# A change to a kernel

A Trainium2 kernel in raw Bass. Each change is traced through the code before it is run; then its result is given, and at the end why.

## The inputs

From the reference program:

~~~python
D_MODEL = 2048
BATCH = 1
SEQ = 256
DEPTH = 2
N_MEM = 256
EPS = 1e-6
N_EVEN = (DEPTH + 1) // 2
N_ODD = DEPTH // 2
SB_HEADS = 4
SB_HEAD_DIM = 256
SB_WIDTH = SB_HEADS * SB_HEAD_DIM
SB_BLOCK = 128
SB_MASK_VALUE = -1e4
POOL_WINDOWS = (2, 4, 8, 16)
POOL_GROUPS = len(POOL_WINDOWS)
POOL_WIDTH = D_MODEL - SB_WIDTH
POOL_GROUP_DIM = POOL_WIDTH // POOL_GROUPS
EVEN_IN = 3 * SB_WIDTH + POOL_WIDTH
GLA_HEADS = 4
GLA_KEY_DIM = D_MODEL // 2
GLA_VAL_DIM = D_MODEL
GLA_HK = GLA_KEY_DIM // GLA_HEADS
GLA_HV = GLA_VAL_DIM // GLA_HEADS
GLA_GATE_RANK = 16
GLA_GATE_NORMALIZER = 16.0
GLA_CHUNK = 64
ODD_IN = 2 * GLA_KEY_DIM + 2 * GLA_VAL_DIM + GLA_GATE_RANK
X_HEADS = 4
X_HEAD_DIM = D_MODEL // X_HEADS
D_FF = -(-8 * D_MODEL // (3 * 256)) * 256
kernel_name = "stickbreak_pool_gla_hybrid_trunk"
F32 = jnp.float32
_drawn_inputs = setup_inputs
def setup_inputs(seed: int = 0) -> dict:
    key = jax.random.key(seed)
    ks = jax.random.split(key, 20)
    def nrm(k, shape, fan_in):
        return jax.random.normal(k, shape, F32) * (fan_in ** -0.5)
    D = D_MODEL
    return {
        "x": jax.random.normal(ks[0], (BATCH, SEQ, D), F32),
        "mem": jax.random.normal(ks[1], (BATCH, N_MEM, D), F32),
        "norms": 1.0 + 0.1 * jax.random.normal(ks[2], (DEPTH, 6, D), F32),
        "mem_norm": 1.0 + 0.1 * jax.random.normal(ks[3], (D,), F32),
        "even_w_in": nrm(ks[4], (N_EVEN, D, EVEN_IN), D),
        "pool_w": nrm(ks[5], (N_EVEN, POOL_GROUPS, POOL_GROUP_DIM, POOL_GROUP_DIM), POOL_GROUP_DIM),
        "pool_scale": 1.0 + 0.1 * jax.random.normal(ks[6], (N_EVEN, POOL_WIDTH), F32),
        "even_w_out": nrm(ks[7], (N_EVEN, D, D), D),
        "odd_w_in": nrm(ks[8], (N_ODD, D, ODD_IN), D),
        "gla_gate_w": nrm(ks[9], (N_ODD, GLA_GATE_RANK, GLA_KEY_DIM), GLA_GATE_RANK),
        "gla_gate_b": 0.1 * jax.random.normal(ks[10], (N_ODD, GLA_KEY_DIM), F32),
        "gla_gnorm": 1.0 + 0.1 * jax.random.normal(ks[11], (N_ODD, GLA_HV), F32),
        "odd_w_out": nrm(ks[12], (N_ODD, GLA_VAL_DIM, D), GLA_VAL_DIM),
        "xattn_wq": nrm(ks[13], (DEPTH, D, D), D),
        "xattn_wk": nrm(ks[14], (DEPTH, D, D), D),
        "xattn_wv": nrm(ks[15], (DEPTH, D, D), D),
        "xattn_wo": nrm(ks[16], (DEPTH, D, D), D),
        "ffn_w_gate": nrm(ks[17], (DEPTH, D, D_FF), D),
        "ffn_w_up": nrm(ks[18], (DEPTH, D, D_FF), D),
        "ffn_w_down": nrm(ks[19], (DEPTH, D_FF, D), D_FF),
    }
def setup_inputs(seed=0):
    import zlib
    import numpy as np
    out = dict(_drawn_inputs(seed))
    spreads = {}
    factors = {}
    for name, (base, spread) in spreads.items():
        noise = np.random.default_rng([zlib.crc32(name.encode()), seed]).standard_normal(out[name].shape)
        drawn = base * np.exp(spread * noise) if base else spread * noise
        out[name] = __import__('jax').numpy.asarray(drawn.astype(out[name].dtype))
    for name, factor in factors.items():
        out[name] = (out[name] * factor).astype(out[name].dtype)
    return out
~~~

## The kernel

This version passes the check below. Parts that the changes do not touch are left out, as marked.

~~~python
from collections import namedtuple
from contextlib import ExitStack
import concourse.bass as bass
from concourse import mybir
F32 = mybir.dt.float32
F32R = mybir.dt.float32r
ALU = mybir.AluOpType
ACT = mybir.ActivationFunctionType
AX_X = mybir.AxisListType.X
P = 128
NB = 512
EPS = 1e-6
# ... lines 13 to 21 left out
def build(nc, x, mem, norms, mem_norm, even_w_in, pool_w, pool_scale, even_w_out, odd_w_in, gate_w,
          gate_b, gnorm, odd_w_out, wq, wk, wv, wo, w_gate, w_up, w_down, out):
    T, D = x.shape
    MT = T // P
    KT = D // P
    FF = w_gate.shape[2]
    FT = FF // P
    LAYERS = norms.shape[0]
    SBH, SBD = 4, 256
    SBW = SBH * SBD
    GH, GK, GV, CH = 4, 256, 512, 64
    NCH = T // CH
    RANK = gate_w.shape[0]
    XH, XD = 4, D // 4
    assert (T, D, MT, KT, LAYERS) == (256, 2048, 2, 16, 2) and FF % NB == 0
    plan = {}
    at = {"c": 0, "n": 0, "g": 0, "a": 0, "u": 0, "r": 0, "rf": 0}
    slot_free = []
    STRIPS = FF // NB
    def stage(name, seven=(), rounds=0, rows=0, taken=True, uses=0):
        pl = plan[name] = dict(at, strips=[])
        for summed in seven:
            st = Strip(at["c"], at["n"], at["g"] if summed else None, at["a"], at["u"])
            pl["strips"].append(st)
            for k in range(8):
                if summed and k == B11:
                    slot_free.append((1, 4 * st.g + 4))
                else:
                    chunk = {B12: 4, B22: 5, B21: 6}.get(k, k + 3) if summed else k
                    slot_free.append((0, 2 * (st.c + chunk + 1)))
            at["c"] += SUMMED if summed else 8
            at["n"] += 8
            at["g"] += 1 if summed else 0
            at["a"] += 2
            at["u"] += 1
        for k in range(rows):
            slot_free.append((0, 2 * (at["c"] + k + 1)))
        at["c"] += rows
        at["n"] += rows
        at["u"] += 1 if rows else 0
        at["u"] += uses
        at["r"] += (rounds if taken else 0) + (1 if rows else 0)
        at["rf"] += rounds
    stage("vec", rounds=1)
    stage("mem_norm", rounds=2)
    for l in range(LAYERS):
        stage(f"mk{l}", (l > 0, True), rounds=2)
        stage(f"mv{l}", (True, True))
    for l in range(LAYERS):
        stage(f"pre_mix{l}", rounds=2)
        if l == 0:
            stage("sb_qk", (False, True), rounds=2)
            stage("sb_z", rounds=1)
            stage("sb_vu", (True, True))
            stage("sb_sum", rounds=1)
            stage("sb_pv", rounds=1)
            stage("pool_mean", rounds=1)
            stage("pool_map", rounds=1)
        else:
            stage("gla_qk", (False, True), rounds=1)
            stage("gla_a", rounds=1)
# ... lines 83 to 89 stand in the diff
            stage("gla_t", rounds=2)
        stage(f"mix_out{l}", (False, False))
        stage(f"pre_x{l}", rounds=2)
        stage(f"xq{l}", (False, True), rounds=2)
        stage(f"x_s{l}", rounds=1)
        stage(f"x_pt{l}", rounds=1)
        stage(f"x_pv{l}", uses=2)
        stage(f"x_out{l}", (False, False))
        stage(f"pre_ff{l}", rounds=2)
        stage(f"gu{l}", (False,) + (True,) * (STRIPS - 1), rounds=STRIPS, taken=False)
        stage(f"down{l}", rows=FT)
    TURNS = ["pre_x0", "pre_ff0", "pre_mix1", "pre_x1", "pre_ff1"]
    NORMS = [f"{n}{l}" for l in range(LAYERS) for n in ("pre_mix", "pre_x", "pre_ff")]
    POSTS = [f"{n}{l}" for l in range(LAYERS) for n in ("mix_out", "x_out", "down")]
    SUM_STAGES = ["mk0", "sb_qk", "xq0", "gu0", "gla_qk", "xq1", "gu1"]
    def turn_counts(name, i):
        pl, k = (plan["gla_qk_end"], 0) if name == "gla_qk" and i else (plan[name], i)
        return pl["r"] + k, pl["rf"] + k
    def roots_until(pre):
        return 2 if pre == "mem_norm" else 4 + 4 * (TURNS.index(pre) + 1)
    def strip_of(name, i=0):
        return plan[name]["strips"][i]
    def sums_used(name, i):
        return strip_of(name, i).c + 6 + W_SLOTS
    def cut(w, s):
        return w.rearrange("(s k p) n -> s p k n", s=4, p=P)[s]
    with ExitStack() as ctx:
        cursor = [(nc.sbuf_base + 31) // 32 * 32]
        def place(name, shape, dt, offset):
            return nc.alloc_sbuf_tensor_at(name, [P] + shape, dt, offset=offset)
        def sb(name, shape, dt=F32):
            size = 4
            for n in shape:
                size *= n
            t = place(name, shape, dt, cursor[0])
            cursor[0] += (size + 31) // 32 * 32
            return t
        def sem(name):
            return ctx.enter_context(nc.semaphore(name))
        KB = 1024
        wide = [sb(f"wide{k}", [CHUNK]) for k in range(WIDE)]
        w_hi = sb("w_hi", [W_SLOTS, CHUNK], F32R)
        w_sum = place("w_sum", [W_SLOTS, CHUNK], F32, cursor[0])
        w_lo = sb("w_lo", [W_SLOTS, CHUNK], F32R)
        xres_at = cursor[0]
        xres = sb("xres", [MT, D])
        act_hi = sb("act_hi", [KT, T], F32R)
        act_lo = sb("act_lo", [KT, T], F32R)
        stage_at = cursor[0]
        nat = sb("nat", [2, MT, NB])
        area = cursor[0]
        cursor[0] += 56 * KB
        pre_gain = place("pre_gain", [D], F32, stage_at)
        gain = place("gain", [D], F32, area + 48 * KB)
        gate_raw = place("gate_raw", [GH * GK], F32, area + 40 * KB)
        gate_st = place("gate_st", [GH * GK], F32R, area + 44 * KB)
        a_st = place("a_st", [T], F32R, area + 27 * KB)
        a_nat = place("a_nat", [MT, 3 * 32], F32, area + 28 * KB)
        gw_raw = place("gw_raw", [KT, RANK], F32, area + 24 * KB)
# ... lines 149 to 169 left out
        gv = place("gv", [MT, D], F32, area + 16 * KB)
# ... lines 171 to 183 left out
        KEPT = ("gu0", "gla_qk", "gu1")
        def sums_of(name):
            return token_sums["v" if name[:2] == "xq" else "kept" if name in KEPT else "x"]
        q_sb = place("q_sb", [NB], F32, area + 44 * KB)
        p5_sb = place("p5_sb", [NB], F32, area + 46 * KB)
# ... lines 189 to 199 left out
        rst, rst_mem = rst_both[:, 0, :], rst_both[:, 1, :]
# ... lines 201 to 213 left out
        ps = ctx.enter_context(nc.psum_tensor("ps", [P, 8, NB], F32))
# ... lines 215 to 314 left out
        def _(sp):
# ... lines 316 to 329 left out
            def strip(st, w0, col0, w1, col1):
# ... lines 331 to 333 left out
                for k, (q, s) in enumerate(order):
                    w, col = ((w0, col0), (w1, col1))[q]
                    load(st.n + k, cut(w, s)[:, :, col:col + NB])
            def strips(name, w, col0=0):
                for i, st in enumerate(plan[name]["strips"]):
                    col = col0 + i * 2 * NB
                    strip(st, w, col, w, col + NB)
            for b in range(4):
                cols = slice(b * NB, (b + 1) * NB)
# ... lines 343 to 346 left out
            for l in range(LAYERS):
# ... lines 348 to 351 left out
                else:
                    strips("gla_qk", odd_w_in)
                    strips("gla_v", odd_w_in, 2 * GH * GK)
# ... lines 355 to 358 left out
                for i, st in enumerate(plan[f"gu{l}"]["strips"]):
                    strip(st, w_gate[l], i * NB, w_up[l], i * NB)
# ... lines 361 to 369 left out
        def _(pool):
# ... lines 371 to 392 left out
            def turn_roots():
                roots([0, 1])
                roots([0, 1], rst)
# ... lines 396 to 435 left out
            for l in range(LAYERS):
# ... lines 437 to 472 left out
                if l < LAYERS - 1:
# ... lines 474 to 477 left out
                    roots([0, 1], rst)
# ... lines 479 to 488 left out
        def _(act):
# ... lines 490 to 509 left out
            def lead(st, before_1=nothing, before_3=nothing, before_2=nothing):
                if st.g is None:
                    split(st, 0)
                    before_1()
                    split(st, 1)
                    split(st, 2)
                    before_3()
                    split(st, 3)
                    return
                hi(st.c, landed(st.n + B11))
                before_1()
                act.wait_ge(add_done, 4 * st.g + 1)
                hi(st.c + 1, w_sum[:, (st.c + 1) % W_SLOTS, :])
                before_2()
                act.wait_ge(add_done, 4 * st.g + 3)
                hi(st.c + 2, wide[(st.n + B11) % WIDE][:])
                before_3()
                hi(st.c + 3, landed(st.n + B21))
# ... lines 528 to 609 left out
            def transposed(name, dst, nxt, before_5=nothing, second=nothing, scale=None, pre=None, at_lead=nothing,
# ... lines 611 to 615 left out
                for i, st in enumerate(pl["strips"]):
# ... lines 617 to 627 left out
                    if st.g is None:
                        rest8(st, before_5, lambda: (first_use(), take_both(st, 0, reuse(0), scale)()))
                        lead(nx, lambda: (take_t(0)(), at_lead()), take_both(st, 1, reuse(1), scale),
                             lambda: token_hi(name))
                    else:
                        rest11(st, nat[:, 1, 0, :], nat[:, 1, 1, :], reuse(1), before_5, before_9, scale, at_end)
                        lead(nx, lambda: (left_banks(st, (nat[:, 0, 0, :], nat[:, 0, 1, :]), free=reuse(0),
# ... lines 635 to 639 left out
            def natural(st, dst, col, nxt, before_5=nothing, before_1=nothing, before_9=nothing, at_end=nothing,
                        scale=None, before_3=nothing, before_7=nothing):
                left, right = slice(col, col + NB), slice(col + NB, col + 2 * NB)
                if st.g is None:
                    rest8(st, before_5, lambda: (take_m0(st, 0, dst[:, 0, left], scale)(), before_7()))
                    lead(nxt, before_1, take_m0(st, 1, dst[:, 0, right], scale))
                    return
                rest11(st, dst[:, 0, right], dst[:, 1, right], (), before_5, before_9, scale)
                at_end()
                lead(nxt, lambda: left_banks(st, (dst[:, 0, left], dst[:, 1, left]), scale=scale), before_3)
# ... lines 650 to 657 left out
            def square_parts(m, last, junk=y):
                for b, n, done in last:
                    act.wait_ge(*done)
                    nc.scalar.activation(junk[:, m, n * NB:(n + 1) * NB], ps[:, b, :], ACT.Square,
# ... lines 662 to 680 left out
            def output(name, st_next, nxt):
                st, st1 = plan[name]["strips"]
                rest8(st)
                lead(st1, lambda: (square_banks([(0, 0)], 0), square_banks([(1, 0)], 1)),
# ... lines 685 to 725 left out
            for l in range(LAYERS):
# ... lines 727 to 738 left out
                natural(mv[0], vx, 0, mv[1], take_k, scale=rst_mem)
# ... lines 740 to 742 left out
                natural(mv[1], vx, 2 * NB, strip_of("mk1" if l == 0 else "sb_qk"), store_k, scale=rst_mem,
                        before_3=round_x if l else nothing)
# ... lines 745 to 747 left out
            for l in range(LAYERS):
                if l == 0:
# ... lines 750 to 766 left out
                    natural(vu_strips[0], vu, 0, vu_strips[1], take_k, before_9=scores, at_end=soft_plus)
# ... lines 768 to 770 left out
                    natural(vu_strips[1], vu, 2 * NB, strip_of("mix_out0"), before_9=weights)
# ... lines 772 to 780 left out
                else:
# ... lines 782 to 803 left out
                    v_strips, r_strips = plan["gla_v"]["strips"], plan["gla_r"]["strips"]
                    take_k = transposed("gla_qk", qk, v_strips[0], late, scale=rst, pre="pre_mix1", at_lead=gate_rank,
# ... lines 806 to 818 left out
                    natural(v_strips[0], gv, 0, v_strips[1], take_k, exp_state, scale=rst, before_7=exp_chunks)
                    natural(v_strips[1], gv, 2 * NB, r_strips[0], exp_query, scale=rst)
# ... lines 821 to 830 left out
                    r0, r1 = r_strips
                    rest11(r0, gr[:, 0, NB:2 * NB], gr[:, 1, NB:2 * NB], scale=rst)
                    lead(r1, lambda: left_banks(r0, [gr[:, m, 0:NB] for m in range(MT)], ACT.Silu, scale=rst))
                    for m in range(MT):
                        act.wait_ge(bank_free[2 + m], r0.u + 2)
                        nc.scalar.activation(gr[:, m, NB:2 * NB], gr[:, m, NB:2 * NB], ACT.Silu).then_inc(r_done, 1)
# ... lines 837 to 844 left out
                    def silu_r(q, m):
# ... lines 846 to 849 left out
                        col = (2 + q) * NB
                        nc.scalar.activation(gr[:, m, col:col + NB], ps[:, 2 * q + m, :], ACT.Silu,
                                             scale=by_token(rst, m)).then_inc(bank_free[2 * q + m], 1)
# ... lines 853 to 890 left out
                def silu(i):
                    for m in range(MT):
# ... lines 893 to 902 left out
                        nc.scalar.activation(nat[:, 1, m, :], ps[:, m, :], ACT.Silu, scale=by_token(rst, m))\
# ... lines 904 to 910 left out
                lead(gu[1], before_2=lambda: token_hi(f"gu{l}"))
                for i in range(1, STRIPS):
# ... lines 913 to 915 left out
                    if i < STRIPS - 1:
                        lead(gu[i + 1], lambda: silu(i))
# ... lines 918 to 935 left out
                if more:
                    late = turn(strip_of("gla_qk"), last, f"pre_mix{l + 1}")
# ... lines 938 to 941 left out
        def _(dve):
# ... lines 943 to 966 left out
            def lead(st, before_1=nothing, before_3=nothing, before_2=nothing):
                if st.g is None:
                    split(st, 0)
                    before_1()
                    split(st, 1)
                    split(st, 2)
                    before_3()
                    split(st, 3)
                    return
                c, g = st.c, st.g
                b11, b12, b22, b21 = (src_of(st.n + k) for k in range(4))
                lo(c, b11)
                before_1()
                loaded(st.n + B11)
                loaded(st.n + B12)
                dve.wait_ge(w_used, c + 2)
                add(w_sum[:, (c + 1) % W_SLOTS, :], b11, b12)
                loaded(st.n + B22)
                dve.wait_ge(add_done, 4 * g + 1)
                add(b12, b22, b12)
                dve.wait_ge(add_done, 4 * g + 2)
                add(b11, b12, b11)
                before_2()
                lo(c + 1, w_sum[:, (c + 1) % W_SLOTS, :])
                lo(c + 2, b11)
                before_3()
                lo(c + 3, b21)
# ... lines 994 to 1076 left out
            def take_m1(st, q, dst, scale=None):
                def run():
                    dve.wait_ge(w_used, st.c + 4 * q + 4 + W_SLOTS)
                    src = ps[:, 2 * q + 1, :]
                    ins = nc.vector.tensor_copy(dst, src) if scale is None else \
                        nc.vector.tensor_scalar(dst, src, scale[:, 1:2], None, ALU.mult)
                    ins.then_inc(bank_free[2 * q + 1], 1)
                return run
            def transposed(name, dst, nxt, before_6=nothing, second=nothing, scale=None, at_lead=nothing,
                           before_7=nothing, before_9=nothing):
                pl, before_5 = plan[name], before_6
                for i, st in enumerate(pl["strips"]):
# ... lines 1089 to 1097 left out
                    if st.g is None:
                        first_sums, other_sums = token_adds(name)
                        rest8(st, nothing, other_sums, lambda: (first_sums(), before_6()))
                        lead(nx, lambda: (take_t(0)(), at_lead()), before_2=lambda: token_lo(name))
                    else:
                        rest11(st, before_5, before_7, before_9)
                        lead(nx, nothing, lambda: (right_banks(st, (nat[:, 1, 0, :], nat[:, 1, 1, :]), scale),
# ... lines 1105 to 1108 left out
            def natural(st, dst, col, nxt, before_5=nothing, before_7=nothing, before_1=nothing, at_end=nothing,
                        scale=None, before_3=nothing):
                right = slice(col + NB, col + 2 * NB)
                if st.g is None:
                    rest8(st, before_5, take_m1(st, 0, dst[:, 1, col:col + NB], scale))
                    lead(nxt, before_1, take_m1(st, 1, dst[:, 1, right], scale))
                    at_end()
                    return
                rest11(st, before_5, before_7)
                lead(nxt, before_1, lambda: (before_3(), right_banks(st, (dst[:, 0, right], dst[:, 1, right]), scale)))
            def scaled_y(b, m, n):
                cols = slice(n * NB, (n + 1) * NB)
                return nc.vector.tensor_tensor(y[:, m, cols], ps[:, b, :], gain[:, cols], ALU.mult)
            def scaled_h(b, m, n):
                cols = slice(n * NB, (n + 1) * NB)
# ... lines 1124 to 1195 left out
            def output(name, st_next, nxt, x_ready=()):
# ... lines 1197 to 1218 left out
                lead(second, scale(0, 0), scale(0, 1))
# ... lines 1220 to 1275 left out
            for l in range(LAYERS):
# ... lines 1277 to 1286 left out
                natural(mv[0], vx, 0, mv[1], take_k, nothing if l else x_normed(0), scale=rst_mem)
                natural(mv[1], vx, 2 * NB, strip_of("mk1" if l == 0 else "sb_qk"), nothing,
                        nothing if l else x_normed(1), scale=rst_mem,
                        before_3=(lambda: rest_transposes("pre_mix0", 0)) if l else nothing)
            for l in range(LAYERS):
                if l == 0:
# ... lines 1293 to 1305 left out
                    natural(vu_strips[0], vu, 0, vu_strips[1], take_k, band_less_one, soft_plus)
# ... lines 1307 to 1313 left out
                    natural(vu_strips[1], vu, 2 * NB, strip_of("mix_out0"), log_weights)
# ... lines 1315 to 1322 left out
                else:
# ... lines 1324 to 1330 left out
                    def rank_natural():
                        for m in range(MT):
                            dve.wait_ge(work_full[WORK + m], plan["gla_a"]["rf"] + 1)
                            nc.vector.tensor_scalar(
                                a_nat[:, m, :].rearrange("p (r j) -> p r j", r=3)[:, :, 0:RANK],
                                ps[:, WORK + m, 0:RANK].unsqueeze(1).broadcast_to([P, 3, RANK]), rst[:, m:m + 1], None,
                                ALU.mult).then_inc(bank_free[WORK + m], 1)
                    def rank_lo():
                        dve.wait_ge(a_done, 1)
                        then(nc.vector.tensor_tensor(a_st[32:48, :], ps[32:48, 4, 0:T], a_st[32:48, :].bitcast(F32),
                                                     ALU.subtract))
                        dve.sem_inc(a_done, 1)
                        dve.sem_inc(bank_free[4], 1)
                    v_strips, r_strips = plan["gla_v"]["strips"], plan["gla_r"]["strips"]
                    take_k = transposed("gla_qk", qk, v_strips[0], late, scale=rst, at_lead=gate_rank,
                                        before_7=rank_natural, before_9=rank_lo)
                    def gate_sum():
                        dve.wait_ge(l_gate, 1)
                        then(nc.vector.tensor_tensor(gate_u[:], gate_u[:], gb[:].rearrange("p k c t -> p k (c t)"),
                                                     ALU.add))
                    def scans(ts):
                        dve.wait_ge(pool_step, 3)
                        for t in ts:
                            ins = nc.vector.tensor_tensor_scan(
                                gb[:, t, :, :].rearrange("p c t -> p (c t)"), scan_m[:].rearrange("p c t -> p (c t)"),
                                gate_u[:, t, :], 0.0, ALU.mult, ALU.add)
                        then(ins)
                    def fours(tns):
                        return tns[:].rearrange("p k c t -> p (k c) t")
                    bc = lambda col: fours(gb)[:, :, col:col + 1].broadcast_to([P, 8 * NCH, CH])
                    def centred():
                        nc.vector.tensor_tensor(fours(gla_e), fours(gb), bc(CH // 2), ALU.subtract)\
                            .then_inc(gate_done, 1)
                    qt = qk[:, 0:8, :].rearrange("p k t -> p (k t)")
                    kt_ = qk[:, 8:16, :].rearrange("p k t -> p (k t)")
                    flat = lambda tns: tns[:].rearrange("p k c t -> p (k c t)")
                    def state_gates():
                        dve.wait_ge(e_done, 1)
                        nc.vector.tensor_tensor(fours(gla_e), bc(CH - 1), fours(gb), ALU.subtract)\
                            .then_inc(e_used, 1)
                    def chunk_forms():
                        nc.vector.scalar_tensor_tensor(out=flat(qi), in0=flat(qi), scalar=GK ** -0.5, in1=qt,
                                                       op0=ALU.mult, op1=ALU.mult)
                        nc.vector.tensor_tensor(flat(ki), flat(ki), kt_, ALU.mult)
                    def state_keys():
                        dve.wait_ge(e_done, 3)
                        nc.vector.tensor_tensor(kt_, kt_, flat(gla_e), ALU.mult).then_inc(e_used, 1)
                    def state_queries():
                        dve.wait_ge(e_done, 4)
                        then(nc.vector.scalar_tensor_tensor(out=qt, in0=flat(gla_e), scalar=GK ** -0.5, in1=qt,
                                                            op0=ALU.mult, op1=ALU.mult))
                    def decayed_queries():
                        then(nc.vector.tensor_tensor(dec3[:].unsqueeze(2), dec[:, :, 1:2], dec[:, :, 2:3],
                                                     ALU.mult))
                        q4 = qk[:, 0:8, :].rearrange("p k (c t) -> p k c t", t=CH)
                        for j, (cq, d) in enumerate(((2, dec[:, :, 1:2]), (3, dec[:, :, 2:3]),
                                                     (3, dec3[:].unsqueeze(2)))):
                            ins = nc.vector.tensor_tensor(qd[:, j, :, :], q4[:, :, cq, :],
                                                          d.broadcast_to([P, 8, CH]), ALU.mult)
                        ins.then_inc(e_used, 1)
                    v0 = v_strips[0]
                    gate_sum()
                    rest8(v0, lambda: (take_k(), scans(range(4))), take_m1(v0, 0, gv[:, 1, 0:NB], rst),
# ... lines 1394 to 1400 stand in the diff
                    pl = plan["gla_o"]
                    for h in range(GH):
                        for m in range(MT):
                            b = WORK + 2 * (h % 2) + m
                            dve.wait_ge(work_full[b], pl["rf"] + h // 2 + 1)
                            nc.vector.tensor_copy(y[:, m, h * GV:(h + 1) * GV], ps[:, b, :])\
                                .then_inc(o_copied, 1)
                    for b in range(WORK, 8):
                        dve.wait_ge(bank_free[b], pl["r"] + 3)
                    nc.vector.tensor_scalar(ovar[:], ossq[:], 1.0 / GV, EPS, ALU.mult, ALU.add)\
                        .then_inc(osq_done, 1)
                    dve.wait_ge(oroot_done, 1)
                    dve.wait_ge(gnorm_in, 16)
                    for h in range(GH):
                        for m in range(MT):
                            cols = slice(h * GV, (h + 1) * GV)
                            ins = nc.vector.scalar_tensor_tensor(
                                out=y[:, m, cols], in0=y[:, m, cols], scalar=orstd[:, 2 * h + m:2 * h + m + 1],
                                in1=gnorm_sb[:], op0=ALU.mult, op1=ALU.mult)
                    ins.then_inc(gnorm_used, 1)
                    def times_gate(m, cols):
                        nc.vector.tensor_tensor(y[:, m, cols], y[:, m, cols], gr[:, m, cols], ALU.mult)\
                            .then_inc(o_done, 1)
                    def first_gates():
                        dve.wait_ge(gnorm_used, 1)
                        for m in range(MT):
                            dve.wait_ge(bank_free[m], r1.u + 2)
                            times_gate(m, slice(0, 3 * NB))
                    def last_gate(m):
                        dve.wait_ge(bank_free[2 + m], r1.u + 2)
                        times_gate(m, slice(3 * NB, 4 * NB))
                    dve.wait_ge(r_done, MT)
                    nxt = strip_of("mix_out1")
                    rest8(r1, before_7=first_gates)
                    last_gate(0)
                    split(nxt, 0)
                    split(nxt, 1)
                    rest_transposes("gla_t", 0)
                    split(nxt, 2)
                    last_gate(1)
                    split(nxt, 3)
                    rest_transposes("gla_t", 1)
                late = output(f"mix_out{l}", strip_of(f"xq{l}"), f"pre_x{l}",
                              ((x_again, 16) if l == 0 else (x_back, 32),))
                def score_scales():
                    root_ready()
                    nc.vector.tensor_scalar(xs_scale, rst, XD ** -0.5, None, ALU.mult).then_inc(xs_ready, 1)
                    nc.vector.tensor_scalar(xs_less, rst, -XD ** -0.5, None, ALU.mult).then_inc(xs_ready, 1)
                take_q = transposed(f"xq{l}", qx, strip_of(f"x_out{l}"), late, second=score_scales)
                def largest(h):
                    dve.wait_ge(work_full[WORK + h], plan[f"x_s{l}"]["rf"] + 1)
                    then(nc.vector.tensor_reduce(xden[:, h, :], ps[:, WORK + h, :].rearrange("p (m t) -> p m t", t=T),
                                                 AX_X, ALU.max))
                    nc.vector.tensor_tensor(xmax[:, h, :], xden[:, h, :], xs_less, ALU.mult)\
                        .then_inc(max_done, MT)
                def shares(h):
                    dve.wait_ge(exp_done, (l * XH + h) * MT + 2)
                    then(nc.vector.reciprocal(xrec[:, h, :], xden[:, h, :]))
                    for m in range(MT):
                        nc.vector.tensor_scalar(px[:, h, m, :], px[:, h, m, :], xrec[:, h, m:m + 1], None, ALU.mult)\
# ... lines 1461 to 1480 left out
                def times_up():
                    for m in range(MT):
# ... lines 1483 to 1487 left out
                        nc.vector.scalar_tensor_tensor(out=nat[:, 0, m, :], in0=ps[:, 2 + m, :],
                                                       scalar=rst[:, m:m + 1], in1=nat[:, 1, m, :],
                                                       op0=ALU.mult, op1=ALU.mult).then_inc(bank_free[2 + m], 1)
                def gather(i):
                    right_banks(gu[i], (q_sb[:], p5_sb[:]))
                    dve.wait_ge(work_full[7], pl["rf"] + i)
                    for m, up in enumerate((q_sb, p5_sb)):
                        dve.wait_ge(bank_free[m], gu[i].u + 2)
                        dve.wait_ge(bank_free[2 + m], gu[i].u + 2)
                        nc.vector.scalar_tensor_tensor(out=nat[:, 0, m, :], in0=up[:], scalar=rst[:, m:m + 1],
# ... lines 1498 to 1501 left out
                lead(gu[1], before_3=times_up, before_2=lambda: token_lo(f"gu{l}"))
                for i in range(1, STRIPS):
                    rest11(gu[i])
                    if i < STRIPS - 1:
                        lead(gu[i + 1], before_3=lambda: gather(i))
# ... lines 1507 to 1533 left out
                if more:
                    late = turn(strip_of("gla_qk"), last_rows(l), f"pre_mix{l + 1}")
# ... lines 1536 to 1549 left out
        def _(pe):
# ... lines 1551 to 1561 left out
            def mms(kt, m, s, k, dst):
                tok, wcols = slice(m * P, (m + 1) * P), slice(k * NB, (k + 1) * NB)
# ... lines 1564 to 1585 left out
            def quad(st, q, after_first=None, ready=None):
                c, use = st.c + 4 * q, st.u + 1
                for m in range(MT):
                    pe.wait_ge(bank_free[2 * q + m], use)
                for s in range(4):
                    pe.wait_ge(lo_done, 2 * (c + s + 1))
                    if s == 1 and after_first is not None:
                        after_first()
                    if ready is not None:
                        ready(s)
                    order = [(k, m) for k in range(4) for m in range(MT)] if s < 3 else \
                        [(k, m) for m in range(MT) for k in range(4)]
                    for k, m in order:
                        last = mms(4 * s + k, m, (c + s) % W_SLOTS, k, ps[:, 2 * q + m, :])
                        if s == 3 and k == 3 and m == 0:
                            last.then_inc(m0_done, 1)
                    last.then_inc(w_used, 1)
            def product(c, lhs, bank, start=False):
                pe.wait_ge(lo_done, 2 * (c + 1))
                for k in range(4):
                    cols = slice(k * NB, (k + 1) * NB)
# ... lines 1607 to 1613 left out
            def strip11(st, name, after_0=None, after_3=None, after_9=None, after_6=None, after_7=None):
                c, snaps = st.c, 5 * st.g
                _, s_hi, s_lo = sums_of(name)
                def sums(t):
                    return s_hi[:, t, :, :], s_lo[:, t, :, :]
                pe.wait_ge(bank_free[0], st.u + 1)
                product(c, tokens(0, 0), 0, True).then_inc(w_used, 1)
                if after_0 is not None:
                    after_0()
                pe.wait_ge(bank_free[2], st.u + 1)
                pe.wait_ge(sums_ready, SUM_STAGES.index(name) + 1)
                product(c + 1, sums(2), 2, True).then_inc(w_used, 1)
                pe.wait_ge(snap, snaps + 1)
                product(c + 2, sums(0), 1).then_inc(w_used, 1)
                product(c + 3, tokens(4, 0), 0).then_inc(w_used, 1)
                if after_3 is not None:
                    after_3()
                pe.wait_ge(snap, snaps + 3)
                product(c + 4, sums(3), 3).then_inc(w_used, 1)
                product(c + 5, sums(1), 2).then_inc(w_used, 1)
                pe.wait_ge(snap, snaps + 5)
                product(c + 6, tokens(4, 1), 1).then_inc(w_used, 1)
                if after_6 is not None:
                    after_6()
                for j in range(7, SUMMED):
                    q, k = (j - 7) // 2, 8 + 4 * ((j - 7) % 2)
                    ins = product(c + j, tokens(k, 0), 2 * q)
                    if j % 2 == 0:
                        ins.then_inc(m0_done, 1)
                    product(c + j, tokens(k, 1), 2 * q + 1).then_inc(w_used, 1)
                    if j == 7 and after_7 is not None:
                        after_7()
                    if j == 9 and after_9 is not None:
                        after_9()
# ... lines 1648 to 1678 left out
            def transposed(name, source=None, sums_at=None, after_first=None, inside=(None,) * 3):
                pl = plan[name]
                for i, st in enumerate(pl["strips"]):
                    def turned(q, i=i):
                        return lambda: transpose_quad(name, i, q)
                    if st.g is None:
                        opening(name, source, turned_by[source])
                        quad(st, 1, turned(0))
                    else:
                        strip11(st, sums_at, after_first, inside[0], turned(0), inside[1], inside[2])
                    after_first = turned(1)
                return after_first
            def output(name, nxt, opened=False, ready=None):
                first, second = plan[name]["strips"]
                if not opened:
                    quad(first, 0, ready=ready)
                quad(first, 1)
                quad(second, 0)
# ... lines 1697 to 1716 left out
            for l in range(LAYERS):
                rest = transposed(f"mk{l}", "mem_norm", "mk0", rest)
                mv = plan[f"mv{l}"]["strips"]
                strip11(mv[0], "mk0", after_0=rest)
                strip11(mv[1], "mk0", after_9=(lambda: turned_by["pre_mix0"](0)) if l else None)
                rest = None
            for l in range(LAYERS):
                if l == 0:
# ... lines 1725 to 1736 left out
                    strip11(vu_strips[0], "sb_qk", after_0=rest, after_3=scores)
# ... lines 1738 to 1746 left out
                    strip11(vu_strips[1], "sb_qk")
# ... lines 1748 to 1758 left out
                        ins.then_inc(work_full[b], 1)
                    pl = plan["pool_mean"]
                    pe.wait_ge(band_done, MT)
                    for g in range(4):
                        b = WORK + g
                        emptied(b, pl)
                        for d in range(2):
                            f = slice(SBW + (2 * g + d) * P, SBW + (2 * g + d + 1) * P)
                            for k in range(MT):
                                ins = mm(ps[:, b, d * T:(d + 1) * T], vu[:, k, f], band[:, g, k, :],
                                         k == 0, k == MT - 1)
                        ins.then_inc(work_full[b], 1)
                    pl = plan["pool_map"]
                    pe.wait_ge(pw_in, 64)
                    for b in range(WORK, 8):
                        emptied(b, pl)
                    for g in range(4):
                        b = WORK + g
                        for d in range(2):
                            for k in range(2):
                                ins = mm(ps[:, b, d * T:(d + 1) * T], pw[:, g, k, d * P:(d + 1) * P],
                                         pooled[:, 2 * g + k, :], k == 0, k == 1)
                        ins.then_inc(work_full[b], 1)
                else:
                    def rank():
                        pl = plan["gla_a"]
                        pe.wait_ge(gw_done, 3)
                        for m in range(MT):
                            emptied(WORK + m, pl)
                            for kt in range(KT):
                                tok = slice(m * P, (m + 1) * P)
                                dst = ps[:, WORK + m, 0:RANK]
                                mm(dst, act_hi[:, kt, tok], gw_hi[:, kt, :], kt == 0, False)
                                mm(dst, act_hi[:, kt, tok], gw_lo[:, kt, :], False, False)
                                ins = mm(dst, act_lo[:, kt, tok], gw_hi[:, kt, :], False, kt == KT - 1)
                            ins.then_inc(work_full[WORK + m], 1)
                        for b in (6, 7):
                            skip(b, pl)
                    def rank_turned():
                        pl = plan["gla_at"]
                        emptied(4, pl)
                        emptied(5, pl)
                        for m in range(MT):
                            ins = mm(ps[0:80, 4, m * P:(m + 1) * P], a_nat[:, m, 0:80], ident[:])
                        ins.then_inc(work_full[4], 1)
                        for b in (5, 6, 7):
                            skip(b, pl)
                    def gates():
                        pl = plan["gla_g"]
                        pe.wait_ge(gw_done, 5)
                        pe.wait_ge(a_done, 2)
                        for b in range(WORK, 8):
                            emptied(b, pl)
                        for t in range(8):
                            b, j = WORK + t // 2, t % 2
                            ins = mm(ps[:, b, j * T:(j + 1) * T], gate_st[0:80, t * P:(t + 1) * P], a_st[0:80, :])
                            if j:
                                ins.then_inc(work_full[b], 1)
                    rest = transposed("gla_qk", "pre_mix1", "gla_qk", None, (rank, rank_turned, gates))
# ... lines 1818 to 1824 stand in the diff
                    for h in range(GH):
                        b = WORK + h
                        emptied(b, pl)
                        for ck in range(NCH):
                            for cq in range(2 * (ck // 2), NCH):
                                rows = slice(CH * (ck % 2), CH * (ck % 2 + 1))
                                col = (ck // 2) * T + cq * CH
                                for d in range(2):
                                    t = 2 * h + d
                                    if ck >= cq:
                                        lhs, rhs = ki[:, t, ck, :], qi[:, t, cq, :]
                                    else:
                                        lhs = qk[:, 8 + t, ck * CH:(ck + 1) * CH]
                                        rhs = qk[:, t, cq * CH:(cq + 1) * CH] if cq == ck + 1 else \
                                            qd[:, decayed[ck, cq], t, :]
                                    ins = mm(ps[rows, b, col:col + CH], lhs, rhs, d == 0, d == 1)
                        ins.then_inc(work_full[b], 1)
                    r0, r1 = plan["gla_r"]["strips"]
                    strip11(r0, "gla_qk")
                    pl = plan["gla_o"]
                    pe.wait_ge(sc_done, 2)
                    for h in range(GH):
                        for m in range(MT):
                            b = WORK + 2 * (h % 2) + m
                            emptied(b, pl, h // 2)
                            for k in range(m + 1):
                                ins = mm(ps[:, b, :], gla_sc[:, h, k, m * P:(m + 1) * P],
                                         gv[:, k, h * GV:(h + 1) * GV], k == 0, k == m)
                            ins.then_inc(work_full[b], 1)
                    quad(r1, 0)
                    turn_o = transposes("gla_t", o_done, MT, y)
                    quad_by_tile(r1, 1, at_end=turn_o)
                    opening("mix_out1", "gla_t", turn_o)
                def mixed(s):
                    if s > 1:
                        for b in (2 * s, 2 * s + 1):
                            pe.wait_ge(bank_free[b], plan["pool_map"]["r"] + 2)
                output(f"mix_out{l}", f"pre_x{l}", l == 1, mixed)
                turn_q = transposed(f"xq{l}", f"pre_x{l}", f"xq{l}")
                pl = plan[f"x_s{l}"]
                pe.wait_ge(kv_in, 32 * (l + 1))
                def scored(h):
                    b = WORK + h
                    emptied(b, plan[f"x_s{l}"])
                    for m in range(MT):
                        for d in range(4):
                            ins = mm(ps[:, b, m * T:(m + 1) * T], qx[:, 4 * h + d, m * P:(m + 1) * P],
                                     kx[:, 4 * h + d, :], d == 0, d == 3)
                    ins.then_inc(work_full[b], 1)
                def turn_shares(h):
                    b = WORK + h
                    pe.wait_ge(p_done, (l * XH + h) * MT + 2)
                    emptied(b, plan[f"x_pt{l}"])
                    for k in range(2):
                        for m in range(MT):
                            ins = nc.tensor.transpose(ps[:, b, k * T + m * P:k * T + (m + 1) * P],
                                                      px[:, h, m, k * P:(k + 1) * P], ident[:])
                    ins.then_inc(work_full[b], 1)
                def weighted(h):
# ... lines 1884 to 1928 left out
                quad(gu[0], 1)
                for i in range(1, STRIPS):
                    strip11(gu[i], f"gu{l}", after_3=lambda: transpose_mid(i - 1))
# ... lines 1932 to 1936 left out
                def row(s, m, start=False, ns=range(4)):
                    tok = slice(m * P, (m + 1) * P)
                    for a, w, st in ((act_hi, w_hi, start), (act_hi, w_lo, False), (act_lo, w_hi, False)):
                        for n in ns:
                            ins = mm(ps[:, WORK * (1 - m) + n, :], a[:, s % 4, tok],
                                     w[:, (pl["c"] + s) % W_SLOTS, n * NB:(n + 1) * NB], st, True, True)
# ... lines 1943 to 2004 left out
~~~

## The check

Each version is built for the chip and then run in the instruction-level simulator with its race detector on. The run must end, and the outputs must be finite and agree with the reference within bounds. A version can fail by a data race, a semaphore race, a deadlock, NaN or inf, wrong values, a read of memory that it has not written, or a refusal by the build. The simulator fills memory that was never written with NaN and refuses most reads of bytes that still belong to an earlier tile.

## Change 1, to the kernel above

~~~diff
--- before.py
+++ after.py
@@ -83,7 +83,7 @@
             stage("gla_at", rounds=1)
             stage("gla_g", rounds=1)
             stage("gla_qk_end", rounds=1)
-            stage("gla_v", (False, True))
+            stage("gla_v", (False, False))
             stage("gla_s", rounds=1)
             stage("gla_r", (True, False))
             stage("gla_o", rounds=GH // 2)
@@ -1394,7 +1394,7 @@
                           lambda: (scans(range(4, 8)), centred()))
                     state_gates()
                     chunk_forms()
-                    lead(v_strips[1], before_3=take_m1(v0, 1, gv[:, 1, NB:2 * NB], rst), before_2=state_keys)
+                    lead(v_strips[1], state_keys, take_m1(v0, 1, gv[:, 1, NB:2 * NB], rst))
                     natural(v_strips[1], gv, 2 * NB, r_strips[0], state_queries, decayed_queries, scale=rst)
                     r0, r1 = r_strips
                     natural(r0, gr, 0, r1, scale=rst)
@@ -1818,7 +1818,8 @@
                     v0, v1 = plan["gla_v"]["strips"]
                     quad(v0, 0, rest)
                     quad(v0, 1)
-                    strip11(v1, "gla_qk")
+                    quad(v1, 0)
+                    quad(v1, 1)
                     pl = plan["gla_s"]
                     pe.wait_ge(e_used, 3)
                     decayed = {(0, 2): 0, (1, 3): 1, (0, 3): 2}
~~~

### Trace

1. The hunks, in order.
- `stage("gla_v", (False, False))`: the plan of strip v1. It affects `g`, chunk counts `c` and `slot_free`, for this strip and the later ones.
- DVE: `lead(v_strips[1], state_keys, take_m1(...))`. `state_keys` moves from `before_2` to `before_1`. It touches `qk` rows 8-15, `gla_e`, `e_done` and `e_used`.
- PE: `strip11(v1, "gla_qk")` becomes `quad(v1, 0)` and `quad(v1, 1)`. This covers banks 0-3, `lo_done`, `w_used`, `m0_done` and `bank_free`.

2. Plan. With `summed` false, `at["c"] += 8` replaces `at["c"] += SUMMED`. `strip11` consumes chunks c to c+6 and then j = 7 up to `SUMMED`, with q = (j-7)//2 reaching 1, so `SUMMED` is 11. Later c values drop by 3 and g by 1. `n`, `a` and `u` still move by 8, 2 and 1. The plain `slot_free` entry is (0, 2*(c+k+1)), one per chunk. The shown waits are built from `st.c`, `st.g` and `st.u`, so they shift together.

3. PE counts for v1. Each `quad` runs s = 0..3 with one `w_used` increment per s. Two quads give 8, matching c+8. `m0_done` rises once per quad, at s == 3, k == 3, m == 0, giving 2. In `strip11` only j = 8 and j = 10 raised it, also 2. `quad` waits for `bank_free[2q+m]` at `st.u + 1` before touching banks 2q and 2q+1. The waits dropped with `strip11` are `sums_ready`, and `snap` at snaps+1, +3 and +5. A plain strip reads no token sums and overlays no partial products, and r0's `snaps = 5 * st.g` falls with its g. The counts balance.

4. Does the DVE `lead` into v1 still work? The plain branch is split 0, `before_1()`, split 1, split 2, `before_3()`, split 3. It never calls `before_2`, which is why the diff moves `state_keys`. That function waits for `e_done` 3. ACT calls `natural(v_strips[0], gv, 0, v_strips[1], take_k, exp_state, ..., before_7=exp_chunks)`. There `exp_chunks` runs in `rest8` and `exp_state` is `before_1` of ACT's lead into v1, after its split 0. Both engines therefore reach their hooks after their own split 0 of v1, before any later chunk. The bodies of `exp_state` and `split` are left out, so their exact waits are unseen. No printed line makes a cycle here.

5. ACT for v1: `natural(v_strips[1], gv, 2 * NB, r_strips[0], exp_query, scale=rst)`. In the plain branch `exp_query` is `before_5` and goes to `rest8`. Banks 0 and 2 go to `take_m0`. The lead into r0 receives `before_1` (nothing) and `take_m0` as `before_3`, and the summed `lead` calls `before_3`. No ACT hook is lost.

6. DVE for v1: `natural(v_strips[1], gv, 2 * NB, r_strips[0], state_queries, decayed_queries, scale=rst)`. The signature is `natural(st, dst, col, nxt, before_5, before_7, before_1, at_end, ...)`, so `before_5` is `state_queries` and `before_7` is `decayed_queries`. Is `before_7` called when `st.g is None`? The branch holds `rest8(st, before_5, take_m1(...))`, `lead(nxt, before_1, take_m1(...))`, `at_end()` and `return`. No term names `before_7`. Only the summed path has `rest11(st, before_5, before_7)`. ACT's version calls `before_7` in its plain branch; DVE's does not. So `decayed_queries` is defined and passed, yet never run.

7. What depended on it? It writes `dec3` and all three planes of `qd`, and ends with `ins.then_inc(e_used, 1)`. The printed `e_used` increments are `state_gates` (1), `state_keys` (2) and `decayed_queries` (3). With the last gone the count stays at 2. After `quad(v1, 1)`, PE meets `pe.wait_ge(e_used, 3)` in front of the score products. Before the change exactly three printed increments met this wait.

8. Does anything else release it? DVE proceeds to `natural(r0, ...)`, which needs PE's products for r0, from `strip11(r0, "gla_qk")`, queued behind the stalled wait. ACT's r0 takes need the same products. No further printed line raises `e_used`; a few ACT and Pool lines are left out, but the balance of three against three leaves no spare increment.

9. The unwritten `qd` would be read by the (0,2), (1,3) and (0,3) products, but those stand behind the same wait, so that read is never issued. Banks 0-3 for v1 are still drained by `take_m0` and `take_m1`; no earlier race appears.

10. Weighing: the dropped hook is certain on every schedule, and its first effect is PE waiting for `e_used` 3 while the count stays at 2. The `qd` read comes later and is never reached. The forecast is a hang in the second layer's GLA scores.

Verdict before the run: it deadlocks (chance of passing: 3 in 100).

### Result

The version deadlocked.

~~~text
DeadlockException: Deadlock detected!
simulate(): machine quiescent with 5 timeline(s) still parked — deadlock:
  Core 0: ACT is stuck at I-3474 (EventSemaphore, just before kernel.py:825): e_used (Sem179) is 2 and must be >= 3. Everything found on this core that adds to it has run; DVE I-6584 (TensorTensor, kernel.py:1377) is the last in program order.
  Core 0: PL is stuck at I-1286 (DMACopy, kernel.py:445): e_used (Sem179) is 2 and must be >= 3. Everything found on this core that adds to it has run; DVE I-6584 (TensorTensor, kernel.py:1377) is the last in program order.
  Core 0: PE is stuck at I-16618 (EventSemaphore, just before kernel.py:1555): e_used (Sem179) is 2 and must be >= 3. Everything found on this core that adds to it has run; DVE I-6584 (TensorTensor, kernel.py:1377) is the last in program order.
  Core 0: DVE is stuck at I-6627 (EventSemaphore, just before kernel.py:960): hi_done (Sem114) is 756 and must be >= 758. ACT I-3499 (Activation, kernel.py:499) would add 2, but comes 16 instructions after I-3474, where ACT is stuck; 235 more instructions would add to it.
  Core 0: SP is stuck at I-766 (DMACopy, kernel.py:329): lo_done (Sem115) is 756 and must be >= 758. DVE I-6628 (TensorTensor, kernel.py:960) would add 2, but comes 1 instruction after I-6627, where DVE is stuck; 235 more instructions would add to it.
~~~

## Trying a fix

Steps 6 and 7 found it: ACT, PL and PE need `e_used` 3, but it stays at 2 after `state_keys` (line 1377), because the plain DVE `natural` drops `before_7`. A repair can run `decayed_queries` in v1's `rest8`, after `state_queries`; forwarding the hook mends every plain call.

~~~diff
--- before.py
+++ after.py
@@ -1111,5 +1111,5 @@
                 right = slice(col + NB, col + 2 * NB)
                 if st.g is None:
-                    rest8(st, before_5, take_m1(st, 0, dst[:, 1, col:col + NB], scale))
+                    rest8(st, before_5, take_m1(st, 0, dst[:, 1, col:col + NB], scale), before_7)
                     lead(nxt, before_1, take_m1(st, 1, dst[:, 1, right], scale))
                     at_end()
~~~

`rest8` already takes a third hook for v0, so `decayed_queries` should run after `state_queries`, fill `qd` and raise `e_used` to 3. Its printed body waits for nothing from PE, so no cycle appears. The hook likely runs before v1's last chunk. The risk is in what the hang hid: r0's first chunks after two plain strips, a left-out count tied to a summed v1, or bytes shared with `qd`. A pass is likely. Chance of passing: 86 in 100.

The patched version passed the check.

The pass confirms that DVE's left-out `rest8` accepts the third hook at this strip and that nothing behind the hang fails in the simulator; the patched version was not run on a chip. The patch cures the fault and keeps both plain strips and the move of `state_keys`. Where `rest8` runs the hook is a guess at left-out lines. Moving `decayed_queries` into the call's `before_5` argument, behind `state_queries`, may be another place to mend.

## Why change 1 failed

The deciding rule comes from the code: a callback passed to a helper runs only on a branch that calls it, and a wait for at least a count never ends when the increments that can still run leave the semaphore below that count; here exactly three were there for a wait for 3. In the kernel before the change v1 was summed, and `rest11` received `before_7`. A chip would hang too: the Trainium skill's page on debugging hangs names unsatisfiable semaphore waits as a usual kernel-level cause.

The trace in hindsight. The forecast of a deadlock was right. Steps 6 and 7 decided it and hold. The result settles the doubt in step 8: everything found that adds to `e_used` had run, so no left-out line raises it further. It also shows ACT and the Pool queue parked on `e_used` directly, where the trace had named only PE at that wait. Step 4 left the hooks of the moved `state_keys` open because bodies were left out; the failing run got past them, and the patched version keeps that move and passes. The recounts of steps 2 and 3 hold: `SUMMED` 11, eight `w_used` increments and two of `m0_done` for v1. In the patched version `decayed_queries` runs again, so the unwritten `qd` of step 9 is gone.

To carry over. When a plan flag moves a helper call to another branch, check that this branch calls every callback the call passes, and recount the semaphore increments inside any callback it drops.
